# A change to a kernel

A Trainium2 kernel in raw Bass for eight cores. Each change is traced through the code before it is run; then its result is given, and at the end why.

## The inputs

From the reference program:

~~~python
D_MODEL = 2048
BATCH = 8
SEQ = 2048
DEPTH = 1
DEC_BATCH = 16
DEC_SEQ = 2048
PAST_LEN = 128
D_MIX = 2048
ATTN_HEADS = 8
ATTN_KV_HEADS = 2
ATTN_HEAD_DIM = 128
ATTN_WIDTH = ATTN_HEADS * ATTN_HEAD_DIM
KV_WIDTH = ATTN_KV_HEADS * ATTN_HEAD_DIM
MLSTM_HEADS = 4
MLSTM_QK_DIM = 128
MLSTM_V_DIM = 256
MLSTM_QK_WIDTH = MLSTM_HEADS * MLSTM_QK_DIM
MLSTM_WIDTH = MLSTM_HEADS * MLSTM_V_DIM
N_GATE_COLS = 4 * MLSTM_HEADS
GRID_W = 64
ROPE_THETA = 10000.0
Q_BLOCK = 128
CHUNK = 128
EPS = 1e-6
IN_SPLITS = (ATTN_WIDTH, KV_WIDTH, KV_WIDTH, ATTN_WIDTH,
             MLSTM_QK_WIDTH, MLSTM_QK_WIDTH, MLSTM_WIDTH, MLSTM_WIDTH, MLSTM_WIDTH,
             N_GATE_COLS)
D_IN_PROJ = ATTN_WIDTH + 2 * KV_WIDTH + ATTN_WIDTH + 2 * MLSTM_QK_WIDTH + 3 * MLSTM_WIDTH + N_GATE_COLS
kernel_name = "hymba_attn_mlstm_bidir_encoder"
def setup_inputs(seed: int = 0) -> dict:
    key = jax.random.key(seed)
    ks = jax.random.split(key, 9)
    x_prompt = jax.random.normal(ks[0], (BATCH, SEQ, D_MODEL), jnp.float32)
    x_sample = jax.random.normal(ks[1], (DEC_BATCH, DEC_SEQ, D_MODEL), jnp.float32)
    norm_g = 1.0 + 0.02 * jax.random.normal(ks[2], (DEPTH, D_MODEL), jnp.float32)
    w_in = jax.random.normal(ks[3], (DEPTH, D_MODEL, D_IN_PROJ), jnp.float32) * (D_MODEL ** -0.5)
    fb = jnp.linspace(3.0, 6.0, MLSTM_HEADS, dtype=jnp.float32)
    zb = jnp.zeros((MLSTM_HEADS,), jnp.float32)
    gate_base = jnp.concatenate([zb, fb, zb, fb])
    b_gates = gate_base[None, :] + 0.1 * jax.random.normal(ks[4], (DEPTH, N_GATE_COLS), jnp.float32)
    q_norm_g = 1.0 + 0.02 * jax.random.normal(ks[5], (DEPTH, ATTN_HEAD_DIM), jnp.float32)
    k_norm_g = 1.0 + 0.02 * jax.random.normal(ks[6], (DEPTH, ATTN_HEAD_DIM), jnp.float32)
    mlstm_norm_g = 1.0 + 0.02 * jax.random.normal(ks[7], (DEPTH, MLSTM_WIDTH), jnp.float32)
    w_out = jax.random.normal(ks[8], (DEPTH, D_MIX, D_MODEL), jnp.float32) * (D_MIX ** -0.5)
    return {"x_prompt": x_prompt, "x_sample": x_sample, "norm_g": norm_g, "w_in": w_in,
            "b_gates": b_gates, "q_norm_g": q_norm_g, "k_norm_g": k_norm_g,
            "mlstm_norm_g": mlstm_norm_g, "w_out": w_out}
~~~

## The kernel

This version passes the check below. Parts that the changes do not touch are left out, as marked.

~~~python
import numpy as np
from contextlib import ExitStack
import ml_dtypes
import concourse.bass as bass
import concourse.mybir as mybir
from concourse.bass_utils import run_bass_kernel_spmd
F32 = mybir.dt.float32
BF16 = mybir.dt.bfloat16
ALU = mybir.AluOpType
AF = mybir.ActivationFunctionType
AX = mybir.AxisListType
D = 2048
SEQ = 2048
NT = SEQ // 128
KC = D // 128
# ... lines 16 to 33 left out
    for nm, (src, cols) in W_TILES.items():
# ... lines 35 to 68 left out
def build_program(nseq=SEQ_PER_CORE):
    nc = bass.Bass("TRN2", target_bir_lowering=False)
    def din(name, shape, dt=F32):
        return nc.dram_tensor(name, shape, dt, kind="ExternalInput").ap()
# ... lines 73 to 84 left out
    y = nc.dram_tensor("y", [nseq, SEQ, D], F32, kind="ExternalOutput").ap()
    wd = {nm: nc.dram_tensor("wd_" + nm, [128, KC, n], BF16, kind="Internal").ap() for nm, n in wcols.items() if nm != 'G'}
    xnd = nc.dram_tensor("xnd", [SEQ, D], BF16, kind="Internal").ap()
    with ExitStack() as es:
        pe, act, dve, pool, sp = nc.tensor, nc.scalar, nc.vector, nc.gpsimd, nc.sync
        def sb(name, shape, dt):
# ... lines 91 to 97 stand in the diff
        cb = sb("cb", [128, 384], BF16)
        ccol = sb("ccol", [128, 1], F32)
        gcol = sb("gcol", [128, KC], F32)
        gqk = sb("gqk", [128, 3, 128], F32)
        biasb = sb("biasb", [128, 16], F32)
        Wg = sb("Wg", [128, KC, 32], BF16)
# ... lines 104 to 113 left out
        def bank(i):
            return PP[i // 2][:, 512 * (i % 2):512 * (i % 2) + 512]
        def bankb(i):
            return PP[i // 2].bitcast(BF16)[:, 1024 * (i % 2):1024 * (i % 2) + 1024]
        def csl(c):
            return slice(c * 128, (c + 1) * 128)
        mixflat = mixT[:, :, :].rearrange("p k t -> p (k t)")
        arflat = arena[:, :]
        def carve(region, off, shape, dt):
            n = int(np.prod(shape[1:]))
            nb = n * (4 if dt == F32 else 2)
            base, size = (arflat, ARENA) if region == 'ar' else (mixflat, 65536)
            assert off % 4 == 0 and off + nb <= size, (region, off, nb)
            v = base[:, off // 2:(off + nb) // 2]
            if dt == F32:
                v = v.bitcast(F32)
            if len(shape) == 3:
                v = v.rearrange("p (a b) -> p a b", a=shape[1])
            return v
        xin = [carve('ar', 8192 * i, [128, D], F32) for i in range(3)] + [carve('mx', 8192 * i, [128, D], F32) for i in range(2)]
# ... lines 134 to 140 stand in the diff
        NPT = 6
        PT = [carve('ar', o, [128, 1024], BF16) for o in (0, 2048, 4096, 6144, 24576, 26624)]
        zb = [carve('ar', 12352 + 1024 * i, [128, 256], F32) for i in range(8)]
        zp = [carve('mx', o + 1024 * i, [128, 256], F32) for o in (20480, 53248) for i in range(4)]
        zpair = [carve('mx', o, [128, 512], F32) for o in (20480, 22528, 53248, 55296)]
        obf = [carve('ar', o, [128, 4, 128], BF16) for o in (28672, 29696, 22528, 23552)]
# ... lines 147 to 163 left out
        Csb = carve('ar', 8224, [128, NT - 1, 257], BF16)
        kxf = carve('ar', 16128, [128, NT - 1, 128], BF16)
        kxb = [carve('ar', 19968 + 256 * i, [128, 128], BF16) for i in range(4)]
        Pm = [[carve('ar', 20992 + 512 * i + 256 * d, [128, 128], BF16) for d in range(2)] for i in range(2)]
        Csf = [carve('ar', 22016 + 768 * i, [128, 257], BF16) for i in range(2)]
        ob = [carve('ar', 23552 + 512 * i, [128, 256], BF16) for i in range(2)]
# ... lines 170 to 176 stand in the diff
        w_ = {nm: sem("w_" + nm) for nm in wcols if nm != 'G'}
# ... lines 178 to 184 stand in the diff
        ld_res = [sem("ld_res%d" % i) for i in range(4)]
        st_y = [sem("st_y%d" % i) for i in range(4)]
        p_xt, p_q, p_qx, p_z, p_sc, p_pv, p_pa, p_g = (sem("p_" + n) for n in ("xt", "q", "qx", "z", "sc", "pv", "pa", "g"))
        p_qk, p_c0, p_v, p_kx, p_st, p_fr, p_nu, p_oz, p_ot, p_o = (sem("p_" + n) for n in ("qk", "c0", "v", "kx", "st", "fr", "nu", "oz", "ot", "o"))
        a_ss, a_xs, a_qs, a_th, a_ex, a_g, a_mq, a_v, a_h, a_oz, a_os, a_mx = (
            sem("a_" + n) for n in ("ss", "xs", "qs", "th", "ex", "g", "mq", "v", "h", "oz", "os", "mx"))
        d_rl, d_xs, d_hT, d_xg, d_t1, d_rq, d_ta, d_qx, d_z, d_r4, d_n4, d_r5, d_n5 = (
            sem("d_" + n) for n in ("rl", "xs", "hT", "xg", "t1", "rq", "ta", "qx", "z", "r4", "n4", "r5", "n5"))
        d_g, d_mk, d_kx, d_ub, d_pm, d_uf, d_mx, d_dn, d_hr, d_h, d_so, d_sz, d_rm, d_ob, d_y, d_hX, d_w = (
            sem("d_" + n) for n in ("g", "mk", "kx", "ub", "pm", "uf", "mx", "dn", "hr", "h", "so", "sz", "rm", "ob", "y", "hX", "w"))
        g_rs, g_t2, g_rq, g_qr, g_two, g_one, g_csb, g_csf, g_rm, g_w = (
            sem("g_" + n) for n in ("rs", "t2", "rq", "qr", "two", "one", "csb", "csf", "rm", "w"))
        def vq(s, p, T):
            return 64 * s + 16 * p + T + 1
        def vz(s, p, T):
            return 64 * s + 16 * p + T + 1
        def vt(s, t):
            return 256 * s + t + 1
# ... lines 203 to 210 left out
        def vh(s, h, c):
            return 64 * s + 16 * h + c + 1
# ... lines 213 to 216 left out
        def vst(s, h, c):
            return 60 * s + 15 * h + 16 - c
# ... lines 219 to 238 left out
        def wslot(nm, s):
            i, c0, c1 = slot(nm, s)
            return WR[i][:, :, c0:c1]
# ... lines 242 to 293 left out
        def at(s, t, kind):
            return [(p, T, b) for k, p, T, b in ready.get((s, t), []) if k == kind]
# ... lines 296 to 301 left out
        def block_of(t):
            return t // 8 - 1 if t % 8 == 0 and t >= 8 else None
        G1, G2, G3, GT = 205, 209, 213, 192
# ... lines 305 to 314 stand in the diff
            ring = {6: None, 7: None}
            def x_transpose(T):
                for half in range(2):
                    if half == 0:
                        pe.wait_ge(a_xs, vp(0, T))
                    else:
                        pe.wait_ge(d_xs, vp(0, T))
                    if T > 0:
                        pe.wait_ge(d_hT, 2 * T - 1 + half)
# ... lines 324 to 326 left out
            def q_unit(s, p, T, b):
                nh = nheads(p)
                ncol = 512 if nh == 3 else 256
                W = wslot(qname(p), s)
                if T == 0:
                    pe.wait_ge(weights_in(qname(p), s), vw(qname(p), s))
                if p == 0:
                    if s == 0:
                        pe.wait_ge(d_hT, 2 * T + 2)
                    elif T == 0:
                        pe.wait_ge(d_hX, 16 * s)
                        pe.wait_ge(d_y, 64 * s)
# ... lines 339 to 345 stand in the diff
            def z_unit(s, p, T, b, half=0):
                W = wslot('Z%d' % p, s)
# ... lines 348 to 354 stand in the diff
                    yield
            def q_transpose(s, T):
                tp = bankb(2)[:, 0:384].rearrange("p (h e) -> p h e", h=3)
                pe.wait_ge(g_qr, vq(s, 0, T))
# ... lines 359 to 411 left out
            def values(s, t):
# ... lines 413 to 429 left out
                m.then_inc(p_pv, 1)
            def gate_products(s, t):
                pg = bank(7)
                if 2 <= t - GT < 10:
                    i = t - GT - 2
                    if i == 0:
                        pe.wait_ge(g_w, 1)
                        pe.wait_ge(wp_['G'], 16)
                        was, pw, iw = ring[7]
                        if was == 'A':
                            pe.wait_ge(a_qs, vq(s, pw, iw))
                        else:
# ... lines 442 to 448 stand in the diff
                elif t == G1:
                    pe.wait_ge(d_g, vg(s, 1))
                    pe.wait_ge(c_f, 16 * s + 16)
                    for c in range(4):
                        m = pe.matmul(pg[:, csl(c)], Gsb[:, csl(c)], cfT[:, 0, :], start=True, stop=True)
                    m.then_inc(p_g, 1)
                elif t == G2:
# ... lines 456 to 460 left out
                    pe.matmul(pg[:, csl(3)], gt["gi"].rearrange("p t c -> p (t c)"), cfT[:, 0, :], start=True, stop=True).then_inc(p_g, 1)
                elif t == G3:
                    pe.wait_ge(d_g, vg(s, 13))
                    pe.matmul(pg[:, csl(0)], cfT[:, 1, :], diag, start=True, stop=True).then_inc(p_g, 1)
# ... lines 465 to 501 left out
            def out_transpose(s, h, c):
# ... lines 503 to 506 left out
                else:
                    pe.wait_ge(d_ub, vst(s, h, 1))
# ... lines 509 to 511 left out
            def states(s, h):
                W = wslot('QKV%d' % h, s)
                pe.wait_ge(weights_in('QKV%d' % h, s), vw('QKV%d' % h, s))
                for tb in (3, 2, 1, 0):
                    for which in range(2):
                        b = 1 - which
                        if tb < 3:
                            if which == 0:
# ... lines 520 to 522 left out
                        elif h == 0:
                            pe.wait_ge(a_ex, vt(s, 255))
# ... lines 525 to 531 stand in the diff
                    for c in range(4 * tb + 3, 4 * tb - 1, -1):
                        i = 15 - c
                        if c == 0:
                            pe.wait_ge(a_v, vh(s, h, 13))
                            pe.wait_ge(a_mq, 16 * s + 4 * h + 4)
                            pe.matmul(bank(7)[:, 0:128], kTm[:, csl(0)], qTm[:, csl(0)], start=True, stop=True).then_inc(p_c0, 1)
                        b = (6, 7, 2, 3)[i % 4]
                        if i >= 4:
                            pe.wait_ge(a_v, vh(s, h, i - 4))
                        elif h == 0:
                            pe.wait_ge(d_z, vz(s, 3, 15))
                            pe.wait_ge(d_g, vg(s, 14))
                        else:
# ... lines 545 to 551 stand in the diff
                        elif h > 0:
                            pe.wait_ge(d_uf, vu(s, h - 1, 14))
# ... lines 554 to 556 left out
                        pe.transpose(bankb(4)[:, 0:128], kTm[:, csl(c)], identb).then_inc(p_kx, 1)
                        if c + 2 < NT:
# ... lines 559 to 564 stand in the diff
                pe.matmul(bank(4)[:, 0:128], kTm[:, csl(c)], qTm[:, csl(c)], start=True, stop=True)
                pe.matmul(bank(4)[:, 128:385], kxf[:, c - 1, :], vext[:, c - 1, :], start=True, stop=True).then_inc(p_fr, 1)
            def numer(s, h, c):
                i = c % 2
                pe.wait_ge(d_pm, vh(s, h, c))
                if c >= 2:
                    pe.wait_ge(d_h, vh(s, h, c - 2))
                else:
                    pe.wait_ge(a_v, vh(s, h, 15))
                if c > 0:
                    pe.wait_ge(g_csf, vu(s, h, c - 1))
                else:
                    pe.wait_ge(g_csb, vst(s, h, 1))
# ... lines 578 to 584 left out
            def outputs(s, h):
                W = wslot('OZ%d' % h, s)
                pe.wait_ge(weights_in('OZ%d' % h, s), vw('OZ%d' % h, s))
                for c in range(NT):
                    b = 6 + c % 2
                    if 0 < c < NT - 1:
                        front(s, h, c + 1)
                    if c > 0:
# ... lines 593 to 608 stand in the diff
                        numer(s, h, 0)
            def project(s):
                for k in range(64):
                    nb, T = divmod(k, NT)
                    W = wslot('OUT%d' % nb, s)
                    if T == 0:
                        pe.wait_ge(weights_in('OUT%d' % nb, s), vw('OUT%d' % nb, s))
                    if k == 0:
                        for i in range(4):
                            pe.wait_ge(ld_mx[i], 128 * (s + 1))
# ... lines 619 to 637 left out
        def scalar_program():
            def x_square(s, T, src, junk):
                b = T % 2
                if s == 0:
                    act.wait_ge(ld_x[T % 5], 16 * (T // 5 + 1))
# ... lines 643 to 655 stand in the diff
            def x_scale(s, T, src, dst):
                b = T % 2
                act.wait_ge(g_rs, vp(s, T))
                act.wait_ge(a_ss, vp(s, T))
                act.activation(dst[:, 0:1024], src[:, 0:1024], AF.Copy, scale=st[:, 4 + b:5 + b]).then_inc(a_xs, 1)
            def q_square(s, p, T, b):
# ... lines 662 to 664 left out
                act.wait_ge(d_xg, vq(s, p, T))
                if vq(s, p, T) > 2:
                    act.wait_ge(d_rq, vq(s, p, T) - 2)
# ... lines 668 to 680 left out
            def z_tanh(s, p, T, b):
                act.wait_ge(p_z, vz(s, p, T))
                if T >= 8 and not early(s, p, T - 8):
                    act.wait_ge(d_n5, vb(s, 8 * p + 2 * (T // 4) - 3))
                elif T < 8 and p > 0:
                    act.wait_ge(d_n5, vb(s, 8 * p + 2 * (T // 4) - 3))
                act.activation(zt(s, p, T), bank(b)[:, 0:256], AF.Tanh, scale=0.5).then_inc(a_th, 1)
            def early_tanh(T):
                act.wait_ge(p_z, vz(0, 0, T + 1))
                act.activation(zpair[T // 2], bank(6 + T // 2 % 2), AF.Tanh, scale=0.5).then_inc(a_th, 2)
            def first_pass(s):
# ... lines 692 to 697 left out
                for T in range(NT):
                    if s == 0 and T + 2 < NT:
                        x_scale(0, T + 2, xin[(T + 2) % 5], xn0[(T + 2) % 3])
                    if s == 0 and T + 3 < NT:
                        x_square(0, T + 3, xin[(T + 3) % 5], xn0[T % 3])
                    if s == 0 and T in (8, 12):
# ... lines 704 to 709 stand in the diff
                    if 0 <= t < 256:
                        act.wait_ge(p_sc, vt(s, t))
# ... lines 712 to 722 stand in the diff
                        act.wait_ge(a_g, 5 * s + 1)
                        act.activation(lf, lf, AF.Ln, bias=1.0).then_inc(a_g, 1)
# ... lines 725 to 731 left out
                        act.wait_ge(d_g, vg(s, 32))
                        act.activation(thr[:, :, :].rearrange("p t c -> p (t c)"), tA, AF.Exp, scale=-1.0).then_inc(a_g, 1)
# ... lines 734 to 762 stand in the diff
                        i = (c - 1) % 2
                        act.wait_ge(d_so, vh(s, h, c - 1))
# ... lines 765 to 779 left out
                    if c < NT:
                        i = c % 2
                        act.wait_ge(p_oz, vh(s, h, c))
# ... lines 783 to 793 left out
        def vector_program():
            def x_var(s, T):
                b = T % 2
                dve.wait_ge(a_ss, vp(s, T))
                if vp(s, T) > 2:
                    dve.wait_ge(g_rs, vp(s, T) - 2)
                dve.tensor_scalar(st[:, 2 + b:3 + b], st[:, b:b + 1], 1.0 / D, EPS, ALU.mult, ALU.add).then_inc(d_rl, 1)
            def x_scale(s, T, src, dst):
                b = T % 2
                dve.wait_ge(g_rs, vp(s, T))
                dve.wait_ge(a_ss, vp(s, T))
                dve.tensor_scalar(dst[:, 1024:2048], src[:, 1024:2048], st[:, 4 + b:5 + b], None, ALU.mult).then_inc(d_xs, 1)
            def x_evict(T):
# ... lines 807 to 813 stand in the diff
                dve.wait_ge(p_q, vq(s, p, T))
                if vq(s, p, T) > 2:
                    dve.wait_ge(g_t2, vq(s, p, T) - 2)
                    dve.wait_ge(d_t1, vq(s, p, T) - 2)
                dve.tensor_tensor(xg[r][:, 0:nh, :], bank(b)[:, 0:nh * 128].rearrange("p (h e) -> p h e", h=nh), gqk[:, 0:nh, :],
                                  ALU.mult).then_inc(d_xg, 1)
            def q_cos(s, p, T):
                nh, r = nheads(p), T % 2
                dve.wait_ge(d_xg, vq(s, p, T))
                dve.wait_ge(ld_rope[r], vrope(s, p, T))
                if vq(s, p, T) > 2:
                    dve.wait_ge(g_qr, vq(s, p, T) - 2)
                dve.tensor_tensor(t1[r][:, 0:nh, :], xg[r][:, 0:nh, :], tab[r][:, 0:1, :].to_broadcast([128, nh, 128]),
                                  ALU.mult).then_inc(d_t1, 1)
            def q_sum(s, p, T):
                nh, r = nheads(p), T % 2
                dve.wait_ge(a_qs, vq(s, p, T))
                if vq(s, p, T) > 2:
                    dve.wait_ge(g_rq, vq(s, p, T) - 2)
                dve.tensor_scalar(st[:, 24 + 4 * r:24 + 4 * r + nh], st[:, 8 + 4 * r:8 + 4 * r + nh], 1.0 / 128, EPS,
                                  ALU.mult, ALU.add).then_inc(d_rq, 1)
# ... lines 835 to 895 left out
            def gate_steps(s, t):
                gi, lf, bb, gbc, imx, Mx, tA = (gt[n] for n in gnames)
                pg = bank(7)
# ... lines 899 to 959 left out
            def attention(s):
                for t in range(-1, 258):
# ... lines 962 to 982 left out
                    for p, T, b in at(s, t, 'Z'):
# ... lines 984 to 986 left out
                        block_end(s, block_of(t - 1))
            def state_b(s, h, c):
# ... lines 989 to 994 stand in the diff
                else:
                    dve.wait_ge(g_csb, vst(s, h, c + 1))
                    dve.wait_ge(d_ub, vst(s, h, c + 1))
                    dve.scalar_tensor_tensor(Ub, Ub, lam[:, c, 4 + h:5 + h], pd, ALU.mult, ALU.add).then_inc(d_ub, 1)
            def masks(s, h, c, src):
                for d in range(2):
                    v = dve.scalar_tensor_tensor(Pm[c % 2][d], src, eX[:, c, 4 * d + h:4 * d + h + 1], maskb[d], ALU.mult, ALU.mult)
                v.then_inc(d_pm, 1)
            def pre_var(s, h, tb, place):
                T = pre(s, h, tb, place)
                if T is not None:
                    x_var(s + 1, T)
# ... lines 1007 to 1017 stand in the diff
                        i = 15 - c
                        if c == 0:
                            dve.wait_ge(p_c0, 4 * s + h + 1)
                            masks(s, h, 0, bank(7)[:, 0:128])
                        tp = bankb(4)[:, 0:128]
                        dve.wait_ge(p_kx, vh(s, h, i))
                        if c < NT - 4:
                            dve.wait_ge(p_st, vst(s, h, c + 4))
                        if c > 0:
                            v = dve.tensor_scalar(kxb[c % 4], tp, eXl[:, c, 4 + h:5 + h], None, ALU.mult)
                        if c < NT - 1:
                            v = dve.tensor_scalar(kxf[:, c, :], tp, eXl[:, c, h:h + 1], None, ALU.mult)
# ... lines 1030 to 1035 stand in the diff
                            pre_scale(s, h, tb, 1)
                state_b(s, h, 1)
            def state_f(s, h, c):
                pd = bank(4)[:, 128:385]
# ... lines 1040 to 1043 left out
                else:
                    dve.wait_ge(d_uf, vu(s, h, c - 1))
                    dve.scalar_tensor_tensor(Uf, Uf, lam[:, c, h:h + 1], pd, ALU.mult, ALU.add).then_inc(d_uf, 1)
            def outputs(s, h):
                for c in range(NT + 1):
# ... lines 1049 to 1075 left out
                    if c > 0:
                        i = (c - 1) % 2
                        dve.wait_ge(a_os, vh(s, h, c - 1))
                        dve.tensor_scalar(st[:, 66 + i:67 + i], st[:, 64 + i:65 + i], 1.0 / 64, 16.0 * EPS, ALU.mult, ALU.add).then_inc(d_rm, 1)
                    if c < NT:
# ... lines 1081 to 1083 left out
                        dve.scalar_tensor_tensor(hA[i], PP[i][:, 512:768], st[:, 61 + 12 * i:62 + 12 * i], hA[i], ALU.mult, ALU.add).then_inc(d_h, 1)
                    if c > 0:
# ... lines 1086 to 1088 left out
                        dve.scalar_tensor_tensor(ob[i], soz[i][:, 0:256], st[:, 68 + i:69 + i], soz[i][:, 256:512],
                                                 ALU.mult, ALU.mult).then_inc(d_ob, 1)
            def project(s):
                for k in range(64):
                    b = k % 4
                    dve.wait_ge(p_o, 64 * s + k + 1)
                    dve.wait_ge(ld_res[b], 16 * (16 * s + k // 4 + 1))
                    if 16 * s + k // 4 > 0:
                        dve.wait_ge(st_y[b], 16 * (16 * s + k // 4))
# ... lines 1098 to 1105 stand in the diff
                attention(s)
                for h in range(4):
                    states(s, h)
                    outputs(s, h)
                project(s)
        def gpsimd_program():
            def x_root(s, T):
                b = T % 2
                pool.wait_ge(d_rl, vp(s, T))
                if vp(s, T) > 2:
                    pool.wait_ge(a_xs, vp(s, T) - 2)
                    pool.wait_ge(d_xs, vp(s, T) - 2)
                pool.tensor_tensor(st[:, 4 + b:5 + b], st[:, 2 + b:3 + b], nhalf, ALU.pow).then_inc(g_rs, 1)
            def q_sin(s, p, T):
                nh, r = nheads(p), T % 2
                xrot = xg[r][:, 0:nh, :].rearrange("p h (r f e) -> p (h r) f e", r=2, f=2)[:, :, ::-1, :]
                pool.wait_ge(d_xg, vq(s, p, T))
                pool.wait_ge(ld_rope[r], vrope(s, p, T))
                if vq(s, p, T) > 2:
                    pool.wait_ge(d_ta, vq(s, p, T) - 2)
# ... lines 1126 to 1138 left out
            def load(nm):
                pool.dma_start(out=wslot(nm, 0), in_=wsrc[nm]).then_inc(wp_[nm], 16)
# ... lines 1141 to 1143 left out
            def first_pass(s):
# ... lines 1145 to 1150 left out
                for T in range(NT):
                    if s == 0 and T + 3 < NT:
                        x_root(0, T + 3)
                    if s == 0 and T == 3:
                        pool.wait_ge(g_w, 1)
                        pool.dma_start(out=Wg[:, :, 0:16], in_=wsrc['G']).then_inc(wp_['G'], 16)
                    q_sin(s, 0, T)
                    q_root(s, 0, T)
            def loads(t):
                if t == 12:
                    pool.wait_ge(p_q, vq(0, 0, 15))
                    saved('AB0')
                    load('AB2')
# ... lines 1164 to 1174 stand in the diff
                if t == 64 + 53:
                    pool.wait_ge(p_q, vq(0, 2, 15))
# ... lines 1177 to 1183 stand in the diff
                    load('QKV0')
            def attention(s):
                for t in range(-1, 260):
# ... lines 1187 to 1192 left out
                    if t == 2:
                        pool.wait_ge(p_sc, vt(s, 0))
# ... lines 1195 to 1203 left out
            def keep_state_b(s, h, c):
                pool.wait_ge(d_ub, vst(s, h, c))
                pool.tensor_copy(Csb[:, c - 1, :], Ub).then_inc(g_csb, 1)
            def states(s, h):
                if h == 0:
                    pool.wait_ge(p_pv, vt(s, 255))
                    pool.memset(vext[:, :, 256:257], 1.0).then_inc(g_one, 1)
                if s == 0:
                    if h == 0:
                        pool.wait_ge(p_z, vz(0, 3, 15))
                        saved('A3')
                        saved('Z3')
                    else:
                        pool.wait_ge(p_oz, vh(0, h - 1, 15))
                        saved('OZ%d' % (h - 1))
# ... lines 1219 to 1233 stand in the diff
                    load('QKV%d' % (h + 1))
                for c in range(NT + 1):
                    if c + 1 < NT:
# ... lines 1237 to 1245 left out
            pool.memset(Wg[:, :, :], 0.0).then_inc(g_w, 1)
# ... lines 1247 to 1257 left out
        def sync_program():
# ... lines 1259 to 1280 left out
            def load(nm, s):
                sp.dma_start(out=wslot(nm, s), in_=wd[nm]).then_inc(w_[nm], 16)
            def save(nm):
                if nseq > 1:
                    sp.wait_ge(wp_[nm], 16)
                    sp.dma_start(out=wd[nm], in_=wslot(nm, 0)).then_inc(w_[nm], 16)
            def first_pass(s):
                if s == 0:
                    sp.dma_start(out=ccol[:], in_=c_col[:]).then_inc(c_a, 16)
                    sp.dma_start(out=cb[:], in_=c_bf[:]).then_inc(c_a, 16)
                    sp.dma_start(out=gcol[:], in_=norm_g[:]).then_inc(c_a, 16)
# ... lines 1292 to 1300 left out
                    sp.wait_ge(wp_['AB0'], 16)
                    for T in range(3, 7):
                        x_load(T)
                else:
                    sp.wait_ge(p_o, 64 * s)
                    load('Z0', s)
                    load('A1', s)
                for T in range(NT):
# ... lines 1309 to 1335 stand in the diff
                sp.dma_start(out=mixT[:, 2 * p + hh, 512 * qb:512 * qb + 512].rearrange("p (q e) -> p q e", q=4),
                             in_=obf[b % 4].rearrange("p q e -> p (q e)"), transpose=True).then_inc(ld_mx[b % 4], 16)
            def attention(s):
                for t in range(-1, 260):
# ... lines 1340 to 1345 left out
                    for p, T, b in at(s, t - 2, 'A'):
                        if t - 2 >= 0:
                            rope_after(s, p, T)
                    for p, T, b in at(s, t - 3, 'A'):
                        if t - 3 >= 0:
# ... lines 1351 to 1378 stand in the diff
                        sp.wait_ge(p_z, vz(s, 3, 15))
                    else:
                        sp.wait_ge(p_oz, vh(s, h - 1, 15))
                    load('OZ%d' % h, s)
                elif h > 0:
# ... lines 1384 to 1389 left out
            def outputs(s, h):
                if h == 3:
                    sp.wait_ge(p_v, vh(s, 3, 15))
                    sp.wait_ge(wp_['OUT0'], 16)
                    if s == 0 and nseq > 1:
                        sp.wait_ge(w_['QKV3'], 16)
                    load('OUT0', s)
                elif s > 0:
                    sp.wait_ge(p_v, vh(s, h, 15))
# ... lines 1399 to 1404 stand in the diff
            def project(s):
                sp.wait_ge(p_oz, vh(s, 3, 15))
                sp.wait_ge(wp_['OUT1'], 16)
                if s == 0 and nseq > 1:
                    sp.wait_ge(w_['OZ3'], 16)
# ... lines 1410 to 1415 left out
                for k in range(64):
                    nb, T = divmod(k, NT)
                    if T == 0 and nb in (1, 2):
                        sp.wait_ge(p_o, 64 * s + k)
                        sp.wait_ge(wp_['OUT%d' % (nb + 1)], 16)
                        load('OUT%d' % (nb + 1), s)
# ... lines 1422 to 1432 stand in the diff
                        sp.dma_start(out=tab[1], in_=c_rope[1]).then_inc(ld_rope[1], 16)
                    sp.wait_ge(d_y, 64 * s + k + 1)
                    sp.dma_start(out=y[s, csl(T), 512 * nb:512 * nb + 512], in_=ysb[k % 4]).then_inc(st_y[k % 4], 16)
# ... lines 1436 to 1444 left out
            for b in range(4):
                sp.wait_ge(st_y[b], 256 * nseq)
# ... lines 1447 to 1482 left out
~~~

## The check

Each version is built for the chip and then run in the instruction-level simulator with its race detector on. The run must end, and the outputs must be finite and agree with the reference within bounds. A version can fail by a data race, a semaphore race, a deadlock, NaN or inf, wrong values, a read of memory that it has not written, or a refusal by the build. The simulator fills memory that was never written with NaN and refuses most reads of bytes that still belong to an earlier tile.

## Change 1, to the kernel above

~~~diff
--- before.py
+++ after.py
@@ -91,7 +91,7 @@
             return es.enter_context(nc.sbuf_tensor(name, shape, dt))
         def sem(name):
             return es.enter_context(nc.semaphore(name))
-        hT = sb("hT", [128, KC, SEQ], BF16)
+        hT = sb("hT", [128, NT, KC, 128], BF16)
         mixT = sb("mixT", [128, KC, SEQ], BF16)
         WR = [sb("WR%d" % i, [128, KC, 512], BF16) for i in range(2)]
         arena = sb("arena", [128, ARENA // 2], BF16)
@@ -134,7 +134,7 @@
         xn0 = [carve('ar', 24576 + 4096 * i, [128, D], BF16) for i in range(2)] + [carve('mx', 16384, [128, D], BF16)]
         PA = PP[2].bitcast(BF16).rearrange("p (k e) -> p k e", k=KC)
         xf = [carve('mx', 49152 + 8192 * i, [128, D], F32) for i in range(2)]
-        xnm = carve('ar', 26624, [128, D], BF16)
+        xnm = [carve('ar', 23552 + 4096 * i, [128, D], BF16) for i in range(2)]
         qT = [carve('mx', 32768 + 8192 * i, [128, 2, SEQ], BF16) for i in range(2)]
         kT = [carve('mx', 49152 + 4096 * i, [128, SEQ], BF16) for i in range(2)]
         vx = [carve(*o, [128, NT, 129], BF16) for o in (('mx', 57344), ('ar', 8192))]
@@ -170,7 +170,7 @@
         soz = [carve('ar', 24576 + 2048 * i, [128, 512], F32) for i in range(2)]
         hA = [carve('ar', 28672 + 1024 * i, [128, 256], F32) for i in range(2)]
         Uf = carve('ar', 39936, [128, 257], F32)
-        Ub = carve('ar', 24576, [128, 257], F32)
+        Ub = carve('ar', 22016, [128, 257], F32)
         xres = [carve('ar', 30720 + 2048 * i, [128, 512], F32) for i in range(4)]
         ysb = [carve('ar', 2048 * i, [128, 512], F32) for i in range(4)]
         wp_ = {nm: sem("wp_" + nm) for nm in wcols}
@@ -178,7 +178,7 @@
         c_a, c_b, c_f = sem("c_a"), sem("c_b"), sem("c_f")
         ld_x = [sem("ld_x%d" % i) for i in range(5)]
         ld_xf = [sem("ld_xf%d" % i) for i in range(2)]
-        st_xn, ld_hT = sem("st_xn"), [sem("ld_hT%d" % i) for i in range(4)]
+        st_xn, ld_hT = [sem("st_xn%d" % i) for i in range(2)], [sem("ld_hT%d" % i) for i in range(4)]
         ld_rope = [sem("ld_rope%d" % i) for i in range(2)]
         ld_qx = [sem("ld_qx%d" % i) for i in range(4)]
         ld_mx = [sem("ld_mx%d" % i) for i in range(4)]
@@ -305,10 +305,9 @@
         def pre(s, h, tb, place):
             if s + 1 >= nseq or h == 3:
                 return None
-            order = [(3, 1)] if h == 0 else []
-            for k in (2, 1, 0) if h == 0 else (3, 2, 1, 0):
-                order += [(k, 0), (k, 1)] if k == 2 or (h == 0 and k == 1) else [(k, 0)]
-            return (0, 6, 11)[h] + order.index((tb, place)) if (tb, place) in order else None
+            order = ([(3, 0), (2, 0), (2, 1), (1, 0), (0, 0)], [(3, 0), (2, 0), (2, 1), (1, 0), (1, 1), (0, 0)],
+                     [(3, 0), (3, 1), (2, 0), (1, 0), (0, 0)])[h]
+            return (0, 5, 11)[h] + order.index((tb, place)) if (tb, place) in order else None
         def vp(s, T):
             return 16 * s + T + 1
         def tensor_program():
@@ -339,7 +338,7 @@
                     if T >= 3:
                         pe.wait_ge(a_qs, vq(s, 0, T - 3))
                 for kc in range(KC):
-                    m = pe.matmul(bank(b)[:, 0:ncol], hT[:, kc, csl(T)], W[:, kc, 0:ncol], start=(kc == 0), stop=(kc == KC - 1))
+                    m = pe.matmul(bank(b)[:, 0:ncol], hT[:, T, kc, :], W[:, kc, 0:ncol], start=(kc == 0), stop=(kc == KC - 1))
                     if kc == KC - 1:
                         m.then_inc(p_q, 1)
                     yield
@@ -348,7 +347,7 @@
                 if T == 0:
                     pe.wait_ge(weights_in('Z%d' % p, s), vw('Z%d' % p, s))
                 for kc in range(KC):
-                    m = pe.matmul(bank(b)[:, 256 * half:256 * half + 256], hT[:, kc, csl(T)], W[:, kc, :],
+                    m = pe.matmul(bank(b)[:, 256 * half:256 * half + 256], hT[:, T, kc, :], W[:, kc, :],
                                   start=(kc == 0), stop=(kc == KC - 1))
                     if kc == KC - 1:
                         m.then_inc(p_z, 1)
@@ -442,7 +441,7 @@
                             pe.wait_ge(d_z, vz(s, pw, iw))
                     for kc in range(2 * i, 2 * i + 2):
                         for j in range(4):
-                            m = pe.matmul(pg[32 * j:32 * j + 32, :], Wg[:, kc, :], hT[:, kc, 512 * j:512 * j + 512],
+                            m = pe.matmul(pg[32 * j:32 * j + 32, :], Wg[:, kc, :], hT[:, 4 * j:4 * j + 4, kc, :],
                                           start=(kc == 0), stop=(kc == KC - 1), tile_position=(0, 32 * j))
                     if i == 7:
                         m.then_inc(p_g, 1)
@@ -525,7 +524,7 @@
                         else:
                             pe.wait_ge(d_h, vh(s, h - 1, 14))
                         for kc in range(KC):
-                            m = pe.matmul(bank(b), W[:, kc, csl(which)], hT[:, kc, 512 * tb:512 * tb + 512], start=(kc == 0), stop=(kc == KC - 1))
+                            m = pe.matmul(bank(b), W[:, kc, csl(which)], hT[:, 4 * tb:4 * tb + 4, kc, :], start=(kc == 0), stop=(kc == KC - 1))
                         m.then_inc(p_qk, 1)
                         if tb == 3 and h > 0:
                             out_transpose(s, h - 1, 14 + which)
@@ -545,7 +544,7 @@
                             pe.wait_ge(d_h, vh(s, h - 1, 15))
                             pe.wait_ge(d_sz, vh(s, h - 1, 14 + i if i < 2 else 15))
                         for kc in range(KC):
-                            m = pe.matmul(bank(b)[:, 0:256], hT[:, kc, csl(c)], W[:, kc, 256:512], start=(kc == 0), stop=(kc == KC - 1))
+                            m = pe.matmul(bank(b)[:, 0:256], hT[:, c, kc, :], W[:, kc, 256:512], start=(kc == 0), stop=(kc == KC - 1))
                         m.then_inc(p_v, 1)
                         if i > 0:
                             pe.wait_ge(d_kx, vh(s, h, i - 1))
@@ -559,6 +558,7 @@
                             state_b(s, h, c + 2)
             def front(s, h, c):
                 if c == 1:
+                    pe.wait_ge(a_v, vh(s, h, 15))
                     pe.wait_ge(d_kx, vh(s, h, 15))
                 else:
                     pe.wait_ge(d_uf, vu(s, h, c - 2))
@@ -593,16 +593,18 @@
                         numer(s, h, c)
                     if c >= 2:
                         pe.wait_ge(d_sz, vh(s, h, c - 2))
+                    elif c == 1:
+                        pe.wait_ge(a_v, vh(s, h, 13))
+                        pe.wait_ge(d_pm, vh(s, h, 0))
                     else:
-                        pe.wait_ge(a_v, vh(s, h, 15))
-                        pe.wait_ge(d_pm, vh(s, h, 0))
+                        pe.wait_ge(a_v, vh(s, h, 12))
                     for kc in range(KC):
-                        m = pe.matmul(bank(b), hT[:, kc, csl(c)], W[:, kc, :], start=(kc == 0), stop=(kc == KC - 1))
+                        m = pe.matmul(bank(b), hT[:, c, kc, :], W[:, kc, :], start=(kc == 0), stop=(kc == KC - 1))
                         if c == 0 and kc == 3:
                             state_b(s, h, 1)
                         if c == 0 and kc == 7:
                             front(s, h, 1)
-                        if c >= 2 and kc == 3:
+                        if c >= 2 and kc == (11 if c == 2 else 3):
                             out_transpose(s, h, c - 2)
                     m.then_inc(p_oz, 1)
                     if c == 0:
@@ -643,13 +645,15 @@
                     if T >= 3:
                         act.wait_ge(p_xt, 2 * (T - 2))
                 else:
-                    act.wait_ge(ld_xf[b], 16 * (8 * (s - 1) + T // 2 + 1))
-                    if T > 0:
-                        act.wait_ge(st_xn, 16 * (16 * (s - 1) + T))
-                    else:
+                    act.wait_ge(ld_xf[1 - b], 16 * (8 * (s - 1) + T // 2 + 1))
+                    if T > 1:
+                        act.wait_ge(st_xn[1 - b], 16 * (8 * (s - 1) + T // 2))
+                    elif T == 0:
                         act.wait_ge(ld_mx[0], 128 * s)
                         act.wait_ge(ld_mx[1], 128 * s)
-                        act.wait_ge(p_pv, vt(s - 1, 255))
+                        act.wait_ge(p_pv, vt(s - 1, 251))
+                    else:
+                        act.wait_ge(ld_mx[3], 128 * s)
                 if vp(s, T) > 2:
                     act.wait_ge(d_rl, vp(s, T) - 2)
                 act.activation(junk, src, AF.Square, accum_out=st[:, b:b + 1]).then_inc(a_ss, 1)
@@ -704,6 +708,32 @@
                         for i in range(2):
                             early_tanh(T - 8 + 2 * i)
                     q_square(s, 0, T, (0, 1, 3)[T % 3])
+            def load(nm, s):
+                act.dma_start(out=wslot(nm, s), in_=wd[nm]).then_inc(w_[nm], 16)
+            def save(nm):
+                if nseq > 1:
+                    act.wait_ge(wp_[nm], 16)
+                    act.dma_start(out=wd[nm], in_=wslot(nm, 0)).then_inc(w_[nm], 16)
+            def weights(s, t):
+                if s > 0:
+                    if t == 12:
+                        act.wait_ge(p_q, vq(s, 0, 15))
+                        load('AB2', s)
+                    elif t == 47:
+                        act.wait_ge(p_q, vq(s, 1, 15))
+                        load('Z1', s)
+                    elif t == 56:
+                        act.wait_ge(p_z, vz(s, 0, 15))
+                        load('Z2', s)
+                    elif t == 64 + 53:
+                        act.wait_ge(p_q, vq(s, 2, 15))
+                        load('A3', s)
+                        load('Z3', s)
+                    elif t == 128 + 57:
+                        act.wait_ge(p_z, vz(s, 2, 15))
+                        load('QKV0', s)
+                elif t in (3, 16, 24, 42, 72, 84, 135, 150, 215):
+                    save(('AB0', 'A1', 'Z0', 'AB2', 'Z1', 'Z2', 'A3', 'Z3', 'QKV0')[(3, 16, 24, 42, 72, 84, 135, 150, 215).index(t)])
             def attention(s):
                 lf, tA = gt["lf"].rearrange("p t c -> p (t c)"), gt["tA"].rearrange("p t c -> p (t c)")
                 for t in range(-1, 257):
@@ -712,11 +742,12 @@
                         if t >= NPT:
                             act.wait_ge(p_pv, vt(s, t - NPT))
                         act.activation(PT[t % NPT], spair[t % 2][:, 0:1024], AF.Exp, scale=128.0 ** -0.5).then_inc(a_ex, 1)
-                    for p, T, b in at(s, t, 'Z'):
-                        z_tanh(s, p, T, b)
                     for p, T, b in at(s, t - 1 if t >= 0 else -1, 'A'):
                         if t != 0:
                             q_square(s, p, T, b)
+                    for p, T, b in at(s, t, 'Z'):
+                        z_tanh(s, p, T, b)
+                    weights(s, t)
                     if t == GT + 15:
                         act.wait_ge(d_g, vg(s, 7))
                         act.activation(lf, lf, AF.Exp, scale=-1.0).then_inc(a_g, 1)
@@ -734,29 +765,30 @@
             def pre_square(s, h, tb, place):
                 T = pre(s, h, tb, place)
                 if T is not None:
-                    x_square(s + 1, T, xf[T % 2], xnm)
+                    x_square(s + 1, T, xf[1 - T % 2], xnm[1 - T % 2])
             def pre_scale(s, h, tb, place):
                 T = pre(s, h, tb, place)
                 if T is not None:
-                    x_scale(s + 1, T, xf[T % 2], xnm)
+                    x_scale(s + 1, T, xf[1 - T % 2], xnm[1 - T % 2])
             def states(s, h):
                 for tb in (3, 2, 1, 0):
                     pre_square(s, h, tb, 0)
                     act.wait_ge(p_qk, 32 * s + 8 * h + 2 * (3 - tb) + 1)
                     act.activation(qTm[:, 512 * tb:512 * tb + 512], bank(1), AF.Copy, scale=128.0 ** -0.5).then_inc(a_mq, 1)
-                    pre_scale(s, h, tb, 0)
                     for c in range(4 * tb + 3, 4 * tb - 1, -1):
                         i = 15 - c
                         b = (6, 7, 2, 3)[i % 4]
                         act.wait_ge(p_v, vh(s, h, i))
                         act.copy(vext[:, c, 0:256], bank(b)[:, 0:256]).then_inc(a_v, 1)
                         if i % 4 == 1:
+                            pre_scale(s, h, tb, 0)
                             pre_square(s, h, tb, 1)
                         if i % 4 == 3:
                             pre_scale(s, h, tb, 1)
             def outputs(s, h):
                 if s + 1 < nseq and h < 3:
-                    act.wait_ge(st_xn, 16 * (16 * s + (6, 11, 16)[h]))
+                    for i in range(2):
+                        act.wait_ge(st_xn[i], 16 * (8 * s + ((2, 3), (5, 6), (8, 8))[h][i]))
                 act.wait_ge(ld_mx[3], 128 * (s + 1))
                 for c in range(NT + 2):
                     if 1 <= c <= NT:
@@ -807,7 +839,7 @@
                 for half in range(2):
                     ks = slice(8 * half, 8 * half + 8)
                     dve.wait_ge(p_xt, 2 * T + half + 1)
-                    dve.tensor_tensor(hT[:, ks, csl(T)], PA[:, ks, :], gcol[:, ks].unsqueeze(2).to_broadcast([128, 8, 128]),
+                    dve.tensor_tensor(hT[:, T, ks, :], PA[:, ks, :], gcol[:, ks].unsqueeze(2).to_broadcast([128, 8, 128]),
                                       ALU.mult).then_inc(d_hT, 1)
             def q_gain(s, p, T, b):
                 nh, r = nheads(p), T % 2
@@ -989,6 +1021,8 @@
                 pd = bank(5)[:, 0:257]
                 dve.wait_ge(p_st, vst(s, h, c))
                 if c == NT - 1:
+                    if h == 0:
+                        dve.wait_ge(ld_mx[2], 128 * (s + 1))
                     if s + h > 0:
                         dve.wait_ge(g_csb, vst(s, h, c) - 1)
                     dve.tensor_copy(Ub, pd).then_inc(d_ub, 1)
@@ -1007,11 +1041,9 @@
             def pre_scale(s, h, tb, place):
                 T = pre(s, h, tb, place)
                 if T is not None:
-                    x_scale(s + 1, T, xf[T % 2], xnm)
+                    x_scale(s + 1, T, xf[1 - T % 2], xnm[1 - T % 2])
             def states(s, h):
                 for tb in (3, 2, 1, 0):
-                    pre_var(s, h, tb, 0)
-                    pre_scale(s, h, tb, 0)
                     dve.wait_ge(p_qk, 32 * s + 8 * h + 2 * (3 - tb) + 2)
                     dve.tensor_copy(kTm[:, 512 * tb:512 * tb + 512], bank(0)).then_inc(d_mk, 1)
                     for c in range(4 * tb + 3, 4 * tb - 1, -1):
@@ -1030,6 +1062,10 @@
                         v.then_inc(d_kx, 1)
                         if c + 2 < NT:
                             state_b(s, h, c + 2)
+                        if i % 4 == 0:
+                            pre_var(s, h, tb, 0)
+                        if i % 4 == 1:
+                            pre_scale(s, h, tb, 0)
                         if i % 4 == 2:
                             pre_var(s, h, tb, 1)
                         if i % 4 == 3:
@@ -1098,8 +1134,10 @@
                     dve.tensor_tensor(ysb[b], bank(b), xres[b], ALU.add).then_inc(d_y, 1)
                     if s + 1 < nseq and k >= 8 and (k - 8) % 3 == 0 and k < 8 + 3 * KC:
                         kc = (k - 8) // 3
-                        dve.wait_ge(ld_hT[kc % 4], 16 * (4 * s + kc // 4 + 1))
-                        dve.tensor_scalar(hT[:, kc, :], hT[:, kc, :], gcol[:, kc:kc + 1], None, ALU.mult).then_inc(d_hX, 1)
+                        if kc == 0:
+                            for i in range(4):
+                                dve.wait_ge(ld_hT[i], 64 * (s + 1))
+                        dve.tensor_scalar(hT[:, :, kc, :], hT[:, :, kc, :], gcol[:, kc:kc + 1], None, ALU.mult).then_inc(d_hX, 1)
             dve.memset(st[:, 81:82], 0.0).then_inc(d_w, 1)
             for s in range(nseq):
                 first_pass(s)
@@ -1164,11 +1202,11 @@
                 if t in (24, 36, 78, 92):
                     nm = 'OUT%d' % (24, 36, 78, 92).index(t)
                     pool.dma_start(out=wd[nm], in_=wsrc[nm]).then_inc(wp_[nm], 16)
-                if t == 48:
+                if t == 47:
                     pool.wait_ge(p_q, vq(0, 1, 15))
                     saved('A1')
                     load('Z1')
-                if t == 57:
+                if t == 56:
                     pool.wait_ge(p_z, vz(0, 0, 15))
                     saved('Z0')
                     load('Z2')
@@ -1177,7 +1215,7 @@
                     saved('AB2')
                     load('A3')
                     load('Z3')
-                if t == 128 + 58:
+                if t == 128 + 57:
                     pool.wait_ge(p_z, vz(0, 2, 15))
                     saved('Z1')
                     saved('Z2')
@@ -1219,15 +1257,16 @@
                     load('OZ%d' % h)
                 for i in range(NT):
                     tb = 3 - i // 4
+                    if 15 - i + 2 < NT:
+                        keep_state_b(s, h, 17 - i)
                     if i % 4 == 0 and pre(s, h, tb, 0) is not None:
                         x_root(s + 1, pre(s, h, tb, 0))
-                    if 15 - i + 2 < NT:
-                        keep_state_b(s, h, 17 - i)
                     if i % 4 == 2 and pre(s, h, tb, 1) is not None:
                         x_root(s + 1, pre(s, h, tb, 1))
                 keep_state_b(s, h, 1)
             def outputs(s, h):
                 pool.wait_ge(ld_mx[2], 128 * (s + 1))
+                pool.wait_ge(g_csb, vst(s, h, 1))
                 if s == 0 and h < 3:
                     pool.wait_ge(p_v, vh(0, h, 15))
                     saved('QKV%d' % h)
@@ -1309,27 +1348,16 @@
                     if s == 0 and T + 7 < NT:
                         x_load(T + 7)
                     rope_after(s, 0, T)
-            def weights(s, t):
-                if s > 0:
-                    if t == 12:
-                        sp.wait_ge(p_q, vq(s, 0, 15))
-                        load('AB2', s)
-                    elif t == 48:
-                        sp.wait_ge(p_q, vq(s, 1, 15))
-                        load('Z1', s)
-                    elif t == 57:
-                        sp.wait_ge(p_z, vz(s, 0, 15))
-                        load('Z2', s)
-                    elif t == 64 + 53:
-                        sp.wait_ge(p_q, vq(s, 2, 15))
-                        load('A3', s)
-                        load('Z3', s)
-                    elif t == 128 + 58:
-                        sp.wait_ge(p_z, vz(s, 2, 15))
-                        load('QKV0', s)
-                else:
-                    for nm in {2: ('AB0',), 18: ('A1',), 26: ('Z0',), 38: ('AB2',), 72: ('Z1',), 84: ('Z2',), 135: ('A3',), 150: ('Z3',), 215: ('QKV0',)}.get(t, ()):
-                        save(nm)
+            def pre_load(s, T):
+                if T == 0:
+                    sp.wait_ge(p_pv, vt(s, 127))
+                elif T == 1:
+                    sp.wait_ge(p_pv, vt(s, 255))
+                elif T < NT:
+                    sp.wait_ge(a_xs, vp(s + 1, T - 2))
+                    sp.wait_ge(d_xs, vp(s + 1, T - 2))
+                if T < NT:
+                    sp.dma_start(out=xf[1 - T % 2], in_=x[s + 1, csl(T), :]).then_inc(ld_xf[1 - T % 2], 16)
             def mix_turn(s, b):
                 p, hh, qb, _ = where(8 * b)
                 sp.wait_ge(d_n5, vb(s, b))
@@ -1351,28 +1379,20 @@
                             q_turn(s, p, T)
                     if block_of(t - 3) is not None:
                         mix_turn(s, block_of(t - 3))
-                    weights(s, t)
                     if t == 192:
                         sp.wait_ge(p_sc, vt(s, 191))
                         sp.dma_start(out=cfT, in_=c_f32[:]).then_inc(c_f, 16)
-            def pre_load(s, T):
-                if T < 2:
-                    sp.wait_ge(p_pv, vt(s, 255))
-                elif T < NT:
-                    sp.wait_ge(a_xs, vp(s + 1, T - 2))
-                    sp.wait_ge(d_xs, vp(s + 1, T - 2))
-                if T < NT:
-                    sp.dma_start(out=xf[T % 2], in_=x[s + 1, csl(T), :]).then_inc(ld_xf[T % 2], 16)
+                    if t == 200 and s + 1 < nseq:
+                        pre_load(s, 0)
             def pre_store(s, h, tb, place):
                 T = pre(s, h, tb, place)
                 if T is not None:
                     sp.wait_ge(a_xs, vp(s + 1, T))
                     sp.wait_ge(d_xs, vp(s + 1, T))
-                    sp.dma_start(out=xnd[csl(T), :], in_=xnm).then_inc(st_xn, 16)
+                    sp.dma_start(out=xnd[csl(T), :], in_=xnm[1 - T % 2]).then_inc(st_xn[1 - T % 2], 16)
                     pre_load(s, T + 2)
             def states(s, h):
                 if h == 0 and s + 1 < nseq:
-                    pre_load(s, 0)
                     pre_load(s, 1)
                 if s > 0:
                     if h == 0:
@@ -1399,6 +1419,12 @@
                     load('QKV%d' % (h + 1), s)
                 if s == 0 and h > 0:
                     save('OZ%d' % h)
+                if h == 3 and s + 1 < nseq:
+                    for i in range(2):
+                        sp.wait_ge(st_xn[i], 128 * (s + 1))
+                    for T in range(NT):
+                        sp.wait_ge(p_oz, vh(s, 3, T))
+                        sp.dma_start(out=hT[:, T, :, :], in_=xnd[csl(T), :], transpose=True).then_inc(ld_hT[T % 4], 16)
             def res_load(s, k):
                 nb, T = divmod(k, NT)
                 sp.dma_start(out=xres[k % 4], in_=x[s, csl(T), 512 * nb:512 * nb + 512]).then_inc(ld_res[k % 4], 16)
@@ -1422,11 +1448,6 @@
                     if k == 48 and s + 1 < nseq:
                         sp.wait_ge(p_o, 64 * s + 48)
                         load('AB0', s + 1)
-                    if s + 1 < nseq and k % 3 == 0 and k < 3 * KC:
-                        kc = k // 3
-                        if kc == 0:
-                            sp.wait_ge(st_xn, 16 * 16 * (s + 1))
-                        sp.dma_start(out=hT[:, kc, :], in_=xnd[:, csl(kc)], transpose=True).then_inc(ld_hT[kc % 4], 16)
                     if s + 1 < nseq and k == 4:
                         sp.wait_ge(g_csf, vu(s, 3, 14))
                         sp.dma_start(out=tab[0], in_=c_rope[0]).then_inc(ld_rope[0], 16)
~~~

### Trace

1. The diff in order.
- hT becomes [128, NT, KC, 128]; every read and write is reindexed.
- xnm becomes two tiles, at arena 23552 and 27648.
- Ub moves from 24576 to 22016.
- st_xn becomes a pair.
- pre() gets a new order of T.
- PE waits in front() and outputs() change, and out_transpose(0) moves to kc == 11.
- x_square, x_scale and pre_load use index 1 - T % 2.
- Weight loads and saves move from the SP queue to Act.
- q_square precedes z_tanh.
- DVE state_b waits on ld_mx[2]; the DVE pre steps move.
- Pool triggers move to 47, 56 and 185; its root follows keep_state_b; a g_csb wait is added.
- pre_load(s, 0) is issued at t == 200.
- The hT transposes move from project to outputs(3), one per T, with one DVE wait at kc == 0.

2. hT layout. The size is unchanged: 16*16*128*2 = 65536 bytes. Token block T and feature block kc give hT[:, T, kc, :] in q_unit, z_unit, values and OZ; 512-token reads use hT[:, 4*j:4*j+4, kc, :], 4*128 = 512 columns in token order. x_evict writes hT[:, T, ks, :], shape [128, 8, 128], matching PA[:, ks, :]. The DVE gain on hT[:, :, kc, :] multiplies feature kc*128+p by gcol[p, kc]. The partition dimension stays dim 0, so the SBUF operand rule is met.

3. Transposed load. `out=hT[:, T, :, :], in_=xnd[csl(T), :], transpose=True` has the form of mix_turn, whose output is [128, 4, 128] from [128, 512] input. Feature kc*128+p of token e lands at [p, kc, e], as the readers expect. The element is 2 bytes and the destination SBUF. The Trainium skill's DMA page warns that transposes from two streams corrupt each other; all printed ones stay on SP, and the DMAs new to Act are plain copies.

4. Does a transpose overwrite hT[:, T] while it is needed? SP waits `p_oz, vh(s, 3, T)`. The OZ matmul of chunk T for h = 3 is the last reader of that chunk, since projections, gates and states precede it on PE, and matmuls complete in order. The xnd read waits st_xn[i] >= 128*(s+1), which is 8 stores * 16 for each parity. ld_hT[T%4] gets 4 increments of 16 per sequence, and DVE waits 64*(s+1) on all four, so only full totals count.

5. The xnm counts. T=0 uses xnm[1], T=1 uses xnm[0]. For T=2 the wait is st_xn[1] >= 16*(8(s-1)+1), the store of T=0; for T=15 it is st_xn[0] >= 16*(8(s-1)+7), the store of T=13. Heads take 5, 6 and 5 tiles: 0..4, 5..10, 11..15. Odd and even stores are then (2,3), (5,6), (8,8), exactly the tuples Act waits on before outputs.

6. xnm[1] spans 27648..31744, over PT[5] (26624..28672), obf[0] and obf[1]. T=0 waits ld_mx[0], ld_mx[1] and p_pv vt(251); the last t with t%6 == 5 is 251. xnm[0] spans 23552..27648, over obf[3], PT[4] and PT[5]; T=1 waits ld_mx[3], and PT[4]'s last t is 250. DVE writes its halves only after g_rs, which follows a_ss.

7. Does xnm[0] meet ob (23552..24576) at a head change? T=5 and T=11 start heads 1 and 2 on xnm[0], while PE transposes ob of chunks 14 and 15 inside states(h). Act's outputs loop runs `range(NT + 2)`, two trips past the last chunk, which fits an eviction after p_ot; the body is left out. With that, Act reaches pre_square after both transposes.

8. Bytes 30720..31744 under xnm[1] are new. The carves that might sit there (lines 147 to 163) are left out. T=4 and T=10 use xnm[1] at tb = 0, so a live tile there, such as the start of qTm, would be damaged. The printed tiles leave 30720..39936, 9216 bytes; two 4096-byte tiles ending at Uf would start at 31744, just where xnm[1] ends. No printed line settles it and none shows a conflict.

9. Ub spans 22016..23044, over obf[2] (22528..23552) and Csf. DVE waits ld_mx[2] at c = 15, h = 0. Pool waits g_csb vst(s,h,1) before Csf is written. At the next head DVE waits p_st, a PE product issued after numer(15), so the Csf reads are over.

10. PSUM. OZ c=0 uses bank 6, last copied at i=12: a_v 12. c=1 uses bank 7, read at i=13 and by masks(0): a_v 13 and d_pm 0. numer(0) on banks 1 and 3 keeps a_v 15. state_b(1) at kc == 3 now runs with only a_v 12 before it. Its vext[1] is copied at i=14. In the states loop state_b(15) at i=2 likewise has no a_v wait ahead of it, so the hidden state_b must carry that wait in the passing code. front(1) gains a_v 15 for vext[0].

11. xf[1] (57344..65536) is loaded at t=200 after p_pv vt(127). vx[0] (57344..61472) serves p=0 and 1, so it is free. cfT's load waits p_sc 191, which points to qT[0], below 49152. xf[0] over kT waits p_pv 255. Later loads wait a_xs and d_xs of T-2.

12. Weights on Act. Pool at t=12 needs the AB0 save, issued by Act at t=3. Pool at 47, 56, 117 and 185 needs saves issued at 16; 24; 42; 72 and 84. Act's saves at 42, 72, 84, 135, 150 and 215 need loads that Pool issued at 12, 47, 56, 117, 117 and 185. No cycle. The wait on p_z at 56 and 185 comes after z_tanh of the same t; the unit schedule is left out, so the one-step shift is not fully checkable.

13. Pre pipeline order. DVE does state_b(17-i), then pre_var at i%4 == 0; Pool does keep_state_b(17-i), then x_root; DVE scales at 1; Act scales at 1 after its copy. PE needs only a_v of i-4, so no cycle forms. SP's pre_store follows both scales and then loads T+2.

14. The forecast is a pass. The riskiest new access is xnm[1] over 27648..31744, closed for PT[5], obf[0] and obf[1] by the ld_mx[0], ld_mx[1] and p_pv 251 waits and for its own stores by the per-parity st_xn waits; its last 1024 bytes rest on left-out carves.

Verdict before the run: it passes the check (chance of passing: 70 in 100).

### Result

The version passed the check. It also gave the right result on a Trainium2 chip.

## Why change 1 passed

A near version failed with a data race:

~~~text
RaceCondition: Single-core race (core 0)
READ(arena) without proper synchronization with prior op WRITE(arena) which is Activation instruction #585, but this READ is only synchronized with Activation instructions through #584.
Prior Instruction I-33897 : ACT TensorCopy out=[dt.bfloat16@arena_set:[[20608, 128], [1, 256]]] in=[dt.float32@PP1_set+512:[[1024, 128], [1, 256]]]  update:S[a_v]++1
Current Instruction I-6396 :  PE Matmult out=[dt.float32@PP2_set+128:[[1024, 128], [1, 257]]] in=[dt.bfloat16@arena_set:[[20608, 128], [1, 257]], dt.bfloat16@arena_set+8064:[[20608, 128], [1, 128]]] start_tensor_calc=True stop_tensor_calc=True tile_size=(128, 128) tile_position=(0, 0)  update:S[p_fr]++1
~~~

From that version to this one:

~~~diff
--- before.py
+++ after.py
@@ -559,4 +559,5 @@
             def front(s, h, c):
                 if c == 1:
+                    pe.wait_ge(a_v, vh(s, h, 15))
                     pe.wait_ge(d_kx, vh(s, h, 15))
                 else:
@@ -1266,4 +1267,5 @@
             def outputs(s, h):
                 pool.wait_ge(ld_mx[2], 128 * (s + 1))
+                pool.wait_ge(g_csb, vst(s, h, 1))
                 if s == 0 and h < 3:
                     pool.wait_ge(p_v, vh(0, h, 15))
~~~

The place that could break is `front(s, h, 1)`, called at `c == 0 and kc == 7`. Its second matmul reads `kxf[:, 0, :]` and `vext[:, 0, :]`. Act writes `vext[:, 0, 0:256]` last, at i = 15, from bank 3. The OZ chunk 0 wait used to be `pe.wait_ge(a_v, vh(s, h, 15))`. This change lowers it to `vh(s, h, 12)`, and `d_kx` comes from DVE, which has not waited, directly or through PE, for Act's copy at i = 15. The added `pe.wait_ge(a_v, vh(s, h, 15))` in `front` restores the order.

The near version lacks that line. Its message names a PE matmul into PP2+128, 257 wide (bank 4, columns 128:385), updating `p_fr`. One input lies at arena +8064 elements, byte 16128, where `kxf` starts. The prior write is an Act copy out of PP1+512, which is bank 3, updating `a_v`. PE was ordered only through Activation #584, likely the i = 14 copy, and #585 is the i = 15 copy. The rule, from the message, is that a read must be ordered after the write.

The other differing line, `pool.wait_ge(g_csb, vst(s, h, 1))`, covers `Ub`, moved to 22016 on top of `Csf[0]` and the start of `Csf[1]`: Pool's last copy from `Ub` finishes before `Csf` is written. What its absence alone would do is not run.

The trace in hindsight. The forecast was right. Step 10 decided it with "front(1) gains a_v 15 for vext[0]", and step 9 closed `Ub` over `Csf` with the `g_csb` wait. Step 14 ranked `xnm[1]` as riskiest, while the near version failed at `vext[0]`.

Step 8 is false: "The printed tiles leave 30720..39936, 9216 bytes". `xres` is printed at 30720 + 2048*i, four tiles of 2048 bytes, so it fills 30720..38912 and only 1024 bytes stay free of printed tiles. `xres` lies under the last 1024 bytes of `xnm[1]`, and so does `xn0[1]` (28672..32768) of the first pass.

Step 10 is false in "now runs with only a_v 12 before it": PE already passed `pe.wait_ge(a_v, vh(s, h, 13))` at `c == 0` in `states`. Copy 14, which `state_b(1)` reads, still needs a later wait. Its "numer(0) on banks 1 and 3" is also doubtful: the printed `i = c % 2` and `PP[i][:, 512:768]` point to `PP[0]`, bank 1, for chunk 0, while bank 3 is in `PP[1]`. Step 13 is false in "PE needs only a_v of i-4": at i = 15 that same printed wait asks for 13, and `state_b(s, h, c + 2)` reads the copy of i - 2. These are still earlier copies, and the run ended without a deadlock.

Steps 7, 8, 10, 11 and 12 rested partly on left-out lines. The simulator found no race there. The message's #584 suggests that the left-out PE `state_b` waits for the i = 14 copy, likely.

To carry over. When a wait at the head of a matmul group is lowered to the count its own bank needs, check every product issued inside that group for operands, here `vext[:, 0, :]`, that the old higher count was ordering.
